# A change to a kernel

A Trainium2 kernel in raw Bass. Each change is traced through the code before it is run; then its result is given, and at the end why.

## The inputs

From the reference program:

~~~python
D_MODEL = 1024
BATCH = 1
SEQ = 1024
DEPTH = 2
EPS = 1e-6
D_ATT = D_MODEL // 2
D_HY = D_MODEL - D_ATT
ATT_HEADS = 4
ATT_V_DIM = D_ATT // ATT_HEADS
ATT_QK_DIM = ATT_V_DIM // 2
ROPE_DIM = ATT_QK_DIM // 4
ROPE_THETA = 500000.0
Q_BLOCK = 128
HY_SHORT_CONV = 3
HY_EMB_BANDS = 16
HY_EMB_DIM = 1 + 2 * HY_EMB_BANDS
HY_FILTER_FF = 64
HY_TARGET = 1e-2
HY_FAST_DECAY = 0.3
HY_SLOW_DECAY = 1.5
HY_MIN_DECAY = math.log(HY_TARGET) / HY_SLOW_DECAY
HY_MAX_DECAY = math.log(HY_TARGET) / HY_FAST_DECAY
IN_EVEN = 3 * D_ATT + 3 * D_HY
ML_HEADS = 4
ML_V_DIM = D_MODEL // ML_HEADS
ML_QK_DIM = ML_V_DIM // 2
ML_CHUNK = 128
SHORT_CONV = 3
ML_QK_W = 2 * ML_HEADS * ML_QK_DIM
IN_ODD = ML_QK_W + 2 * D_MODEL + 4 * ML_HEADS
N_GROUPS = 4
EXPERTS_PER_GROUP = 8
N_EXPERTS = N_GROUPS * EXPERTS_PER_GROUP
TOP_K = 2
D_EXPERT = D_MODEL // 2
MOE_BLOCK = 128
N_EVEN = (DEPTH + 1) // 2
N_ODD = DEPTH // 2
kernel_name = 'hybrid_diffattn_hyena_mlstm_hmoe_encoder'
~~~

The reference program's inputs, by name, type and shape:

~~~text
x: float32 [1, 1024, 1024]
mix_norm: float32 [2, 1024]
ffn_norm: float32 [2, 1024]
ev_w_in: float32 [1, 1024, 3072]
ev_q_norm: float32 [1, 64]
ev_k_norm: float32 [1, 64]
ev_lam_q1: float32 [1, 64]
ev_lam_k1: float32 [1, 64]
ev_lam_q2: float32 [1, 64]
ev_lam_k2: float32 [1, 64]
ev_subln: float32 [1, 128]
ev_hy_conv_w: float32 [1, 3, 1536]
ev_hy_conv_b: float32 [1, 1536]
ev_hy_f_w1: float32 [1, 33, 64]
ev_hy_f_b1: float32 [1, 64]
ev_hy_f_freq: float32 [1, 64]
ev_hy_f_w2: float32 [1, 64, 64]
ev_hy_f_b2: float32 [1, 64]
ev_hy_f_w3: float32 [1, 64, 1024]
ev_hy_skip: float32 [1, 512]
ev_w_out: float32 [1, 1024, 1024]
od_w_in: float32 [1, 1024, 3088]
od_conv_w: float32 [1, 3, 1024]
od_conv_b: float32 [1, 1024]
od_gate_b: float32 [1, 16]
od_out_norm: float32 [1, 1024]
od_w_out: float32 [1, 1024, 1024]
moe_wg: float32 [2, 1024, 4]
moe_bg: float32 [2, 4]
moe_we: float32 [2, 1024, 32]
moe_be: float32 [2, 32]
moe_w1: float32 [2, 32, 1024, 512]
moe_w3: float32 [2, 32, 1024, 512]
moe_w2: float32 [2, 32, 512, 1024]
~~~

## The kernel

This version passes the check below. Parts that the changes do not touch are left out, as marked.

~~~python
from contextlib import ExitStack
import numpy as np
import concourse.bass as bass
from concourse import mybir
F32 = mybir.dt.float32
F32R = mybir.dt.float32r
I32 = mybir.dt.int32
ALU = mybir.AluOpType
ACT = mybir.ActivationFunctionType
AX = mybir.AxisListType.X
P = 128
D = 1024
T = 1024
NT = T // P
# ... lines 15 to 26 left out
MH = 4
MV = 256
MVA = MV + 1
GROWS = 36
NEG = -1e30
KSCALE = 128 ** -0.5
NG = 4
# ... lines 34 to 52 left out
def build(nc, I, out):
    ctx = ExitStack()
    with ctx:
# ... lines 56 to 68 left out
        def take(n):
            assert n <= POOL, n
            return pool[:n]
# ... lines 72 to 79 left out
        def sb(stack, name, shape, dt=F32, side=None):
            return stack.enter_context(nc.sbuf_tensor(name, shape, dt, side=side))
# ... lines 82 to 96 left out
        psum = ctx.enter_context(nc.psum_tensor("psum", [P, 8, 512], F32))
# ... lines 98 to 128 left out
        def refill(sp, first, last, done, each):
            for n in range(first, last):
                if n + RING < S_END:
                    sp.wait_ge(done, each * (n - first + 1))
# ... lines 133 to 146 left out
        def first_norm(src, gain):
            (gain_in, squared, mean_ok, root_ok, recip_ok, xn_ok, tr_lo, tr_hi, copied_lo, copied_hi) = take(10)
            x_in = pool[10:10 + NT // 2]
            with ExitStack() as st:
# ... lines 151 to 158 left out
                with nc.Block() as block:
# ... lines 160 to 188 left out
                    def _(dve):
# ... lines 190 to 197 left out
                        nc.vector.reciprocal(rs[:], sd[:]).then_inc(recip_ok, 1)
                        dve.wait_ge(recip_ok, 1)
# ... lines 200 to 224 left out
        def attention_project(q, kH, kL, v):
            (proj, qk_read, squared, summed, mean_ok, root_ok, normed, turned, qk_moved, v_copied, tab_in,
             chain, x_high, x_rest, w_high, w_rest, k_rest) = take(17)
            with ExitStack() as st:
# ... lines 229 to 241 left out
                with nc.Block() as block:
# ... lines 243 to 279 left out
                    def _(act):
                        def split_w(c):
                            chunk_wait(act, S_ATT + c)
                            for half in range(2):
                                ks = slice(4 * half, 4 * half + 4)
                                nc.scalar.copy(wH[:, c % 2, ks, :], wide(S_ATT + c)[:, ks, :]).then_inc(w_high, 1)
                        def split_x(i):
                            if i < 3 * NT:
                                if i >= 2:
                                    act.wait_ge(proj, i - 1)
                                nc.scalar.copy(xH[:, i % 2, :, :], tile(i % NT)).then_inc(x_high, 1)
# ... lines 291 to 300 left out
                        for i in range(STEPS):
# ... lines 302 to 307 left out
                            nc.scalar.activation(stat[:, 1, i % 2, :], stat[:, 0, i % 2, :], ACT.Sqrt,
                                                 scale=(64.0 if i < NT else 1.0)).then_inc(root_ok, 1)
# ... lines 310 to 314 left out
                        for j in range(NT):
                            act.wait_ge(proj, STEPS + j + 1)
                            nc.scalar.copy(v[:, j, :], psum[:, (STEPS + j) % 4, :]).then_inc(v_copied, 1)
# ... lines 318 to 394 left out
        def attention(q, kH, kL, v, o):
            (scored, max_neg, expd, comb, turned_lo, turned_hi, wt_lo, wt_hi, summed, o_copied, lam_in, lam_ok,
             chain, q_high, q_rest) = take(15)
            with ExitStack() as st:
# ... lines 399 to 401 left out
                wT = sb(st, "attn_wT", [P, 2, NT, P])
# ... lines 403 to 414 left out
                with nc.Block() as block:
# ... lines 416 to 470 left out
                    def _(pool_e):
                        for i in range(STEPS):
                            h, j = divmod(i, NT)
                            b, piece = i % 2, q[:, h, j * P:(j + 1) * P]
                            if i >= 2:
                                pool_e.wait_ge(scored, 2 * i - 2)
                            nc.gpsimd.tensor_copy(qH[:, b, :], piece).then_inc(q_high, 1)
                            pool_e.wait_ge(q_high, i + 1)
# ... lines 479 to 522 left out
                    def _(act):
# ... lines 524 to 536 left out
                        def keep(i):
                            h, j = divmod(i, NT)
                            act.wait_ge(summed, i + 1)
                            nc.scalar.activation(o[:, j, h * DV:(h + 1) * DV], psum[:, OB, (i % 2) * DV:(i % 2 + 1) * DV],
                                                 ACT.Copy, scale=r[:, i, 0:1]).then_inc(o_copied, 1)
# ... lines 542 to 558 left out
        def head_norm(name, o, heads, width, gain, post, gate, yT):
# ... lines 560 to 564 left out
            with ExitStack() as st:
# ... lines 566 to 570 left out
                with nc.Block() as block:
# ... lines 572 to 582 left out
                    def _(act):
                        def squares(j):
                            if j >= 2:
                                act.wait_ge(squared, j - 1)
                            for h in range(heads):
                                cols = slice(h * width, (h + 1) * width)
# ... lines 589 to 608 left out
                    def _(dve):
# ... lines 610 to 619 left out
                        for j in range(NT):
# ... lines 621 to 625 left out
                            for h in range(heads):
                                cols = slice(h * width, (h + 1) * width)
# ... lines 628 to 630 left out
                            ins.then_inc(scaled, 1)
                    if gate is not None:
                        @block.gpsimd
                        def _(pool_e):
                            for j in range(NT):
                                pool_e.wait_ge(scaled, j + 1)
                                pool_e.wait_ge(gate_in[j % 2], 16 * (j // 2 + 1))
# ... lines 638 to 640 left out
                    def _(pe):
                        for j in range(NT):
                            pe.wait_ge(scaled if gate is None else gated, j + 1)
# ... lines 644 to 653 left out
        def out_phase(name, yT, yL, s0, xsrc, xdst, gain):
# ... lines 655 to 657 left out
            with ExitStack() as st:
# ... lines 659 to 667 left out
                dst = xdst.rearrange("(j p) d -> p j d", p=P)
                STEPS = 2 * NT
                with nc.Block() as block:
                    @block.sync
                    def _(sp):
# ... lines 673 to 675 left out
                        for j in range(NT):
                            sp.wait_ge(added, NT + j + 1)
                            sp.dma_start(dst[:, j, :], x_all[:, j, :]).then_inc(stored, 16)
# ... lines 679 to 692 left out
                    def _(act):
                        def split_w(c):
                            chunk_wait(act, s0 + c)
                            for half in range(2):
                                ks = slice(4 * half, 4 * half + 4)
                                nc.scalar.copy(wH[:, c, ks, :], wide(s0 + c)[:, ks, :]).then_inc(w_high, 1)
                        for j in range(NT):
                            js = slice(j * P, (j + 1) * P)
                            nc.scalar.copy(yH[:, :, js], yT[:, :, js]).then_inc(y_high, 1)
# ... lines 702 to 751 left out
                    def _(dve):
# ... lines 753 to 772 left out
                        for i in range(STEPS):
# ... lines 774 to 784 left out
                            nc.vector.reciprocal(rs[:, one], sd[:, one]).then_inc(recip_ok, 1)
                            dve.wait_ge(recip_ok, j + 1)
# ... lines 787 to 797 left out
        def hyena_project(z, yT, xnH, o, gain, post, hidden, consts):
# ... lines 799 to 801 left out
            with ExitStack() as st:
# ... lines 803 to 832 left out
                with nc.Block() as block:
# ... lines 834 to 844 left out
                    def _(pe):
                        def turn(j):
                            pe.wait_ge(scaled, j + 1)
# ... lines 848 to 882 left out
                    def _(act):
# ... lines 884 to 901 left out
                        def split_w(i):
                            if i < STEPS:
# ... lines 904 to 907 left out
                                nc.scalar.copy(wH[:, i % 2, :, :], block_of(wide, i)).then_inc(w_high, 1)
                        split_w(0)
                        for n in range(4):
                            nc.scalar.copy(xnH[x_piece(n)], xnT[x_piece(n)]).then_inc(x_high, 1)
# ... lines 912 to 935 left out
                    def _(dve):
# ... lines 937 to 961 left out
                        def scale(j):
                            dve.wait_ge(root_ok, j + 1)
                            dve.wait_ge(chain, did(nc.vector.reciprocal(rs[:, j, :], sd[:, j, :])))
# ... lines 965 to 968 left out
                            ins.then_inc(scaled, 1)
# ... lines 970 to 987 left out
                        for i in range(STEPS):
# ... lines 989 to 1001 left out
                            dst = (z[:, ct, :], a, yT[:, 4 + ct, :])[c]
# ... lines 1003 to 1018 left out
        def hyena_filter(z, zT, hidden, consts, hs, hd, hinv):
# ... lines 1020 to 1023 left out
            with ExitStack() as st:
                dec = sb(st, "hy_decay", [P, 2, 512])
                both_abs = sb(st, "hy_abs", [P, 2, 2, 512])
                size = sb(st, "hy_size", [P, 2, 512])
# ... lines 1028 to 1030 left out
                with nc.Block() as block:
# ... lines 1032 to 1064 left out
                    def _(act):
# ... lines 1066 to 1071 left out
                        for n in range(NT):
# ... lines 1073 to 1079 left out
                            if n == 0:
                                act.wait_ge(sized, 1)
                                nc.scalar.activation(total[0:1, :], hs[0:1, 0, :], ACT.Abs).then_inc(patched, 1)
                            if n % 2 == 0:
                                act.wait_ge(turned, n + 1)
                                nc.scalar.copy(zT[:, n, :], psum[:, 4, :]).then_inc(moved[0], 1)
                    @block.gpsimd
                    def _(pool_e):
                        pool_e.wait_ge(patched, 1)
                        for n in range(1, NT):
                            pool_e.wait_ge(sized, n + 1)
                            if n > 1:
                                pool_e.wait_ge(gathered_up, n - 1)
                            nc.gpsimd.tensor_tensor(total[:], total[:], size[:, n % 2, :], ALU.add).then_inc(gathered_up, 1)
                    @block.vector
                    def _(dve):
# ... lines 1096 to 1118 left out
                        nc.vector.reciprocal(hinv[:], psum[:, SUM + 1, 0:HC]).then_inc(row_ok, 1)
# ... lines 1120 to 1124 left out
        def hyena_forward(z, zT, hs, hd, Z):
# ... lines 1126 to 1128 left out
            with ExitStack() as st:
# ... lines 1130 to 1140 left out
                with nc.Block() as block:
# ... lines 1142 to 1171 left out
                    def _(act):
                        def keep(r, dst, rows=slice(None)):
                            act.wait_ge(done, r + 1)
                            nc.scalar.copy(dst, psum[rows, r % 8, :]).then_inc(copied, 1)
# ... lines 1176 to 1188 left out
                    def _(dve):
# ... lines 1190 to 1196 left out
                        for kt in range(NF):
# ... lines 1198 to 1202 left out
                            for s in range(4):
                                dst = acc if s == 0 else tmp
# ... lines 1205 to 1267 left out
        def router(layer, slots, slot_gate, ctrl):
            (tab_in, logit_ok, shifted, expd, picked, placed, marked, listed, chain, moved) = take(10)
            with ExitStack() as st:
# ... lines 1271 to 1286 left out
                gi = t("gi", [P, NT, NG])
# ... lines 1288 to 1318 left out
                with nc.Block() as block:
                    @block.sync
                    def _(sp):
                        for dst, src in ((wr, I["r_w"][layer]), (br, I["r_b"][layer].partition_broadcast(P)),
                                         (cst, I["c_router"].partition_broadcast(P)), (tok, I["c_tok"])):
                            sp.dma_start(dst[:], src).then_inc(tab_in, 16)
# ... lines 1325 to 1359 left out
                    def _(dve):
# ... lines 1361 to 1366 left out
                        def cols(a, n):
# ... lines 1368 to 1462 left out
        def experts(layer, slots, slot_gate, total):
# ... lines 1464 to 1468 left out
            with ExitStack() as st:
                nm = str(layer)
# ... lines 1471 to 1490 left out
                def first(e):
# ... lines 1492 to 1508 left out
                with nc.Block() as block:
# ... lines 1510 to 1539 left out
                    def _(pool_e):
                        def fetch(b, e):
                            if not (first(e) or second(e)):
                                pool_e.wait_ge(x_hi, e - 1)
                            nc.gpsimd.tensor_copy(idx[:, b:b + 1], slots[:, bass.ds(e, 1)]).then_inc(idx_ok, 1)
                            pool_e.wait_ge(idx_ok, e + 1)
                            pool_e.sem_inc(met, 1)
# ... lines 1547 to 1551 left out
                        def give(b, e):
                            if not first(e):
                                pool_e.wait_ge(given, gave + 16 * e)
                            nc.gpsimd.tensor_copy(yidx[:, b:b + 1], slots[:, bass.ds(e, 1)]).then_inc(yidx_ok, 1)
                            pool_e.wait_ge(yidx_ok, e + 1)
                            pool_e.wait_ge(y_moved, e + 1)
                            pool_e.sem_inc(met, 1)
# ... lines 1559 to 1563 left out
                        pool_e.wait_ge(blank, 1)
# ... lines 1565 to 1575 left out
                    def _(pe):
                        def product(banks, xh, xl, b, e, c, half, ks):
# ... lines 1578 to 1580 left out
                            for o, bank in enumerate(banks):
                                cols = slice(512 * o, 512 * o + 512)
# ... lines 1583 to 1588 left out
                            for o, bank in enumerate(banks):
                                cols = slice(512 * o, 512 * o + 512)
# ... lines 1591 to 1648 left out
                    def _(act):
                        def split(b, e, c, half):
# ... lines 1651 to 1655 left out
                            nc.scalar.copy(half_of(wH, b, e, c, half), raw(e, c, half)).then_inc(w_high, 1)
                        def move_x(e):
                            for half, turned in ((0, x_lo), (1, x_hi)):
                                act.wait_ge(turned, e + 1)
                                nc.scalar.copy(xgH[:, 4 * half:4 * half + 4, :], quarter(half)).then_inc(xh_ok, 1)
                        def store_y(b, e, at_e, c):
# ... lines 1662 to 1664 left out
                            nc.scalar.activation(y[:, b, :], psum[:, 5:7, :].rearrange("p a b -> p (a b)"), ACT.Copy,
                                                 scale=slot_gate[:, bass.ds(e, 1)]).then_inc(y_moved, 1)
# ... lines 1667 to 1671 left out
                        def move_hid(e):
                            act.wait_ge(h_turned, e + 1)
                            nc.scalar.copy(hidH[:], quarter(4)).then_inc(hh_ok, 1)
# ... lines 1675 to 1744 left out
        def overflow(layer, slots, slot_gate, ctrl, total):
# ... lines 1746 to 1750 left out
            with ExitStack() as st:
                nm = str(layer)
                idx = sb(st, "oidx" + nm, [P, 1], I32)
                xg = sb(st, "oxg" + nm, [P, D])
                xgT = sb(st, "oxgT" + nm, [P, KD, P])
                act_h = sb(st, "oact_h" + nm, [P, DE])
                hid = sb(st, "ohid" + nm, [P, DE])
                hidT = sb(st, "ohidT" + nm, [P, 4, P])
                y = sb(st, "oy" + nm, [P, D])
                w = sb(st, "ow" + nm, [P, 3, 4096])
# ... lines 1761 to 1769 left out
                with nc.Block() as block:
# ... lines 1771 to 1778 left out
                    def _(pool_e):
                        nc.gpsimd.memset(xg[:], 0.0).then_inc(blank, 1)
                        pool_e.wait_ge(blank, 1)
                        def one(i):
                            nc.gpsimd.tensor_copy(idx[:], slots[:, bass.ds(i + NE, 1)]).then_inc(idx_ok, 1)
                            pool_e.wait_ge(idx_ok, i + 1)
                            pool_e.sem_inc(met, 1)
                            pool_e.indirect_dma_start(
# ... lines 1787 to 1790 left out
                            pool_e.wait_ge(ye_lo, i + 1)
                            pool_e.wait_ge(ye_hi, i + 1)
                            pool_e.sem_inc(met, 1)
                            pool_e.indirect_dma_start(
# ... lines 1795 to 1797 left out
                        run(pool_e, one)
                    @block.tensor
                    def _(pe):
                        def one(i):
# ... lines 1802 to 1814 left out
                            ins.then_inc(h_ok, 1)
# ... lines 1816 to 1831 left out
                    def _(act):
                        def one(i):
                            act.wait_ge(x_turned, i + 1)
                            nc.scalar.copy(xgT[:, 0:4, :], quarter(0)).then_inc(xt_lo, 1)
                            act.wait_ge(h_ok, i + 1)
                            nc.scalar.activation(act_h[:], psum[:, 2, :], ACT.Silu).then_inc(silu_ok, 1)
                            act.wait_ge(y_ok, i + 1)
                            nc.scalar.activation(y[:, 0:512], psum[:, 5, :], ACT.Copy,
                                                 scale=slot_gate[:, bass.ds(i + NE, 1)]).then_inc(ye_lo, 1)
# ... lines 1841 to 1856 left out
        def renorm(src, gain):
            (gain_in, squared, mean_ok, root_ok, recip_ok, xn_ok, tr_lo, tr_hi, copied_lo, copied_hi) = take(10)
            x_in = pool[10:10 + NT]
            with ExitStack() as st:
# ... lines 1861 to 1866 left out
                with nc.Block() as block:
# ... lines 1868 to 1874 left out
                    def _(act):
# ... lines 1876 to 1881 left out
                        def move(j):
                            act.wait_ge(tr_lo, j + 1)
                            nc.scalar.copy(xnT[:, 0:4, j * P:(j + 1) * P],
# ... lines 1885 to 1896 left out
                    def _(dve):
# ... lines 1898 to 1909 left out
                        for j in range(NT):
                            one = slice(j, j + 1)
                            dve.wait_ge(root_ok, j + 1)
                            nc.vector.reciprocal(rs[:, one], sd[:, one]).then_inc(recip_ok, 1)
                            if j + 1 < NT:
                                mean(j + 1)
                            dve.wait_ge(recip_ok, j + 1)
# ... lines 1917 to 1937 left out
        def moe(layer, total):
            with ExitStack() as m:
                nm = str(layer)
                slots = sb(m, "slots" + nm, [P, NBLKP], I32)
                slot_gate = sb(m, "slot_gate" + nm, [P, NBLKP])
                ctrl = sb(m, "ctrl" + nm, [P, 17], I32)
# ... lines 1944 to 1947 left out
        def ml_project_qk(qkT, G, xnH):
            (proj, padded, convolved, silued, weights_in, edges, evac, chain, x_high, x_rest, w_high, w_rest,
             gate_high, gate_rest) = take(14)
            with ExitStack() as st:
# ... lines 1952 to 1966 left out
                with nc.Block() as block:
# ... lines 1968 to 1998 left out
                    def _(act):
                        def split_w(i):
                            if i < CONV:
# ... lines 2002 to 2005 left out
                                nc.scalar.copy(wH[:, i % 2, :, :], block_of(wide, i)).then_inc(w_high, 1)
                        def silu(i):
                            act.wait_ge(convolved, i + 1)
                            nc.scalar.activation(qkT[:, i, :], acc[:, i % 2, :], ACT.Silu).then_inc(silued, 1)
                        split_w(0)
                        for n in range(4):
                            nc.scalar.copy(xnH[x_piece(n)], xnT[x_piece(n)]).then_inc(x_high, 1)
                        split_w(1)
                        act.wait_ge(weights_in, 48)
                        nc.scalar.copy(gwH[:], gw[:]).then_inc(gate_high, 1)
                        for i in range(CONV):
# ... lines 2017 to 2019 left out
                            nc.scalar.copy(up[:, i % 2, 1:T + 1],
# ... lines 2021 to 2026 left out
                        for j in range(NT):
                            act.wait_ge(proj, CONV + j + 1)
                            nc.scalar.copy(G[:, j, :], psum[:, j, 0:4 * GROWS]).then_inc(evac, 1)
# ... lines 2030 to 2064 left out
        def ml_project_vo(vA, xnH):
            (proj, evac, staged0, staged1, edges, w_high, w_rest) = take(7)
            staged = (staged0, staged1)
            with ExitStack() as st:
                so = sb(st, "ml_sigmoid_o", [P, 2, MV])
                wH = sb(st, "w_high_vo", [P, 2, KD, MV], F32R)
                C0 = S_ML + 2
                HEADS = 2 * MH
                STEPS, O0 = HEADS * NT, MH * NT
                def columns(w, n):
                    return w(C0 + n // 2)[:, :, (n % 2) * MV:(n % 2 + 1) * MV]
                with nc.Block() as block:
# ... lines 2077 to 2080 left out
                    def _(pe):
                        for s in range(STEPS):
# ... lines 2083 to 2088 left out
                            for k in range(KD):
                                last = split_product(psum[:, s % 8, 0:MV], (xnH[:, k, js], xnL[:, k, js]),
# ... lines 2091 to 2094 left out
                    def _(act):
                        def split_w(n):
                            if n < HEADS:
# ... lines 2098 to 2101 left out
                                nc.scalar.copy(wH[:, n % 2, :, :], columns(wide, n)).then_inc(w_high, 1)
# ... lines 2103 to 2105 left out
                        for s in range(STEPS):
                            n, j = divmod(s, NT)
                            act.wait_ge(proj, s + 1)
                            bank = psum[:, s % 8, 0:MV]
                            if s < O0:
                                nc.scalar.copy(vA[:, j, n, 0:MV], bank).then_inc(evac, 1)
                            else:
# ... lines 2113 to 2117 left out
                                act.dma_start(so_d[j * P:(j + 1) * P, (n - MH) * MV:(n - MH + 1) * MV], so[:, b, :]
# ... lines 2119 to 2124 left out
                    def _(dve):
                        nc.vector.memset(vA[:, :, :, MV:MVA], 1.0).then_inc(edges, 1)
# ... lines 2127 to 2131 left out
        def ml_gates(G, cols, colb, apr, qkT, kn):
            (bias_in, rows_ok, shifted, sized, expd, logd, ready, powered, turned, moved, flipped, diag_ok,
             chain, k_turned, k_moved) = take(15)
            with ExitStack() as st:
# ... lines 2136 to 2144 left out
                with nc.Block() as block:
# ... lines 2146 to 2149 left out
                    def _(pe):
                        for gate in range(2):
                            for c in range(NT):
                                dst = psum[0:GROWS, 2 * gate + c // 4, (c % 4) * P:(c % 4 + 1) * P]
                                o = 2 * GROWS * gate
                                nc.tensor.matmul(dst, G[:, c, o:o + GROWS], ident[:], start=True, stop=False)
                                last = nc.tensor.matmul(dst, G[:, NT - 1 - c, o + GROWS:o + 2 * GROWS], flip[:],
                                                        start=False, stop=True)
                        last.then_inc(rows_ok, 1)
                        for j in range(NT):
                            if j >= 2:
                                pe.wait_ge(k_moved, j - 1)
                            for h in range(MH):
                                last = nc.tensor.transpose(psum[:, 4 + j % 2, h * P:(h + 1) * P],
                                                           qkT[:, 4 + h, j * P:(j + 1) * P], ident[:])
# ... lines 2165 to 2175 left out
                        nc.tensor.matmul(psum[:, 7, 0:160], flip[:], cols[:, :, :, 32:36],
# ... lines 2177 to 2182 left out
                    def _(act):
# ... lines 2184 to 2186 left out
                        nc.scalar.activation(KW, KW, ACT.Exp, scale=-1.0).then_inc(expd, 1)
                        act.wait_ge(expd, 1)
                        nc.scalar.activation(KW, KW, ACT.Ln, bias=1.0).then_inc(logd, 1)
                        for j in range(NT):
                            act.wait_ge(k_turned, j + 1)
                            nc.scalar.copy(kn[:, j, :], psum[:, 4 + j % 2, :]).then_inc(k_moved, 1)
# ... lines 2193 to 2195 left out
                        nc.scalar.activation(ENM, ENM, ACT.Exp, scale=-1.0).then_inc(powered, 1)
                        nc.scalar.activation(KW, KW, ACT.Exp).then_inc(powered, 1)
                    @block.vector
                    def _(dve):
# ... lines 2200 to 2224 left out
                        did(V.tensor_tensor(chunked(WI), mst[:, 0:NT].unsqueeze(2).broadcast_to([GROWS, NT, P]),
# ... lines 2226 to 2229 left out
                        V.tensor_tensor(ap[:].unsqueeze(2), mst[:, 0:NT].unsqueeze(2), last, ALU.subtract
# ... lines 2231 to 2233 left out
                        V.tensor_tensor(dg[:], ap[:].unsqueeze(2).broadcast_to([GROWS, NT, GROWS]),
                                        ident[0:GROWS, 0:GROWS].unsqueeze(1).broadcast_to([GROWS, NT, GROWS]),
                                        ALU.mult).then_inc(diag_ok, 1)
                        dve.wait_ge(turned, 1)
                        flat = cols[:].rearrange("p q c g -> p (q c g)")
                        for b in range(3):
                            n = min(14, 5 * NT - 14 * b) * GROWS
                            V.tensor_copy(flat[:, b * 14 * GROWS:b * 14 * GROWS + n], psum[:, 4 + b, 0:n]
                                          ).then_inc(moved, 1)
                        dve.wait_ge(flipped, 1)
                        dve.wait_ge(moved, 3)
                        step(V.tensor_copy(colb[:], psum[:, 7, 0:160].rearrange("p (q c h) -> p q c h", q=5, c=NT)))
                        did(V.tensor_scalar(cols[:, 1, :, :], cols[:, 1, :, :], KSCALE, None, ALU.mult))
                        did(V.tensor_scalar(colb[:, 1, :, :], colb[:, 1, :, :], KSCALE, None, ALU.mult))
                        dve.wait_ge(flipped, 2)
# ... lines 2249 to 2266 stand in the diff
                STATED = UNITS - 2 * MH
                def unit(u):
                    c, gi = divmod(u, 2 * MH)
                    d, h = divmod(gi, MH)
                    n = NT - 1 - c if d else c
                    col = (lambda q: colb[:, q, c, h:h + 1]) if d else (lambda q: cols[:, q, c, h:h + 1])
                    return c, d, h, gi, n, col
                with nc.Block() as block:
                    @block.tensor
                    def _(pe):
                        def scores(u):
                            c, d, h, gi, n, col = unit(u)
                            b = SB[u % 3]
# ... lines 2280 to 2286 stand in the diff
                                pe.wait_ge(c_ok, u - 2 * MH + 1)
                                if u - 2 * MH >= 1:
                                    pe.wait_ge(t_ok, u - 2 * MH)
                                nc.tensor.matmul(psum[:, QB, 0:MVA], qkT[:, h, t], C[:, gi, :],
                                                 start=True, stop=True).then_inc(qc_ok, 1)
                        def values(u):
                            c, d, h, gi, n, col = unit(u)
                            b = u % 2
                            pe.wait_ge(scw_ok, u + 1)
                            if u >= 2:
                                pe.wait_ge(num_ok, u - 1)
                            nc.tensor.matmul(psum[:, 4 + b, 0:MVA], scw[:, b, :], vA[:, n, h, :],
                                             start=True, stop=True).then_inc(v_ok, 1)
                            if u < STATED:
                                pe.wait_ge(kw_ok, u + 1)
                                if u >= 2:
                                    pe.wait_ge(c_ok, u - 1)
                                nc.tensor.matmul(psum[:, 6 + b, 0:MVA], kw[:, b, :], vA[:, n, h, :],
                                                 start=True, stop=True).then_inc(cc_ok, 1)
                        scores(0)
                        scores(1)
                        for u in range(UNITS):
                            if u + 2 < UNITS:
                                scores(u + 2)
                            values(u)
                    @block.scalar
                    def _(act):
                        def inter(u):
                            c, d, h, gi, n, col = unit(u)
                            if c:
                                act.wait_ge(qc_ok, u - 2 * MH + 1)
                                if u - 2 * MH >= 3:
                                    act.wait_ge(num_ok, u - 2)
                                nc.scalar.activation(t1[:, u % 3, :], psum[:, QB, 0:MVA], ACT.Copy,
# ... lines 2321 to 2345 stand in the diff
                        did = Tally(chain)
                        def exponent(u):
                            c, d, h, gi, n, col = unit(u)
                            dve.wait_ge(s_ok, u + 1)
                            if u >= 2:
                                dve.wait_ge(w_ok, u - 1)
                            V.scalar_tensor_tensor(out=e0[:, u % 2, :], in0=psum[:, SB[u % 3], P:2 * P], scalar=col(0),
# ... lines 2353 to 2376 stand in the diff
                                    V.scalar_tensor_tensor(out=C[:, gi, :], in0=C[:, gi, :],
                                                           scalar=apr[:, c, 32 * d + h:32 * d + h + 1],
                                                           in1=psum[:, 6 + b, 0:MVA], op0=ALU.mult, op1=ALU.add
# ... lines 2380 to 2400 stand in the diff
                                exponent(u + 1)
                            weigh(u)
                            if u:
                                finish(u - 1)
                        finish(UNITS - 1)
                end_phase()
        first_norm(I["x"], I["mix_norm"][0, :])
        with ExitStack() as mixer:
            with ExitStack() as att:
                q = sb(att, "q_turned", [P, AH, T], side="right")
                kH = sb(att, "k_high", [P, AH, T], F32R, side="right")
                kL = sb(att, "k_rest", [P, AH, T], F32R, side="right")
                v = sb(att, "v_att", [P, NT, 512], side="right")
                attention_project(q, kH, kL, v)
                yT, yL = sb_pair(mixer, "yT", [P, KD, T])
                o = yT[:, 4:8, :].rearrange("p k t -> p (k t)").rearrange("p (j c) -> p j c", j=NT)
                attention(q, kH, kL, v, o)
            with ExitStack() as hy:
                z = sb(hy, "z", [P, HC, T])
                hinv = sb(hy, "hinv", [P, HC])
                with ExitStack() as filt:
# ... lines 2422 to 2429 left out
                    hs, hd = both[:, 0:NT, :], both[:, NT:2 * NT, :]
                    hyena_filter(z, zT, hidden, consts, hs, hd, hinv)
                Z = sb(hy, "Z", [P, 4, NF, 512])
                hyena_forward(z, zT, hs, hd, Z)
                hyena_inverse(z, zT, Z, hinv, yT)
            out_phase("0", yT, yL, S_OUT0, I["x"], xs, I["ffn_norm"][0, :])
        moe(0, xs)
        renorm(xs, I["mix_norm"][1, :])
        hs = xnT[:].rearrange("p k t -> p (k t)").rearrange("p (j c) -> p j c", j=NT)
        with ExitStack() as ml:
            qkT = sb(ml, "ml_qkT", [P, 8, T])
            G = sb(ml, "ml_G", [P, NT, 4 * GROWS])
            with ExitStack() as proj:
                xnH = sb(proj, "xn_high1", [P, KD, T], F32R, side="right")
                ml_project_qk(qkT, G, xnH)
                vA = sb(ml, "ml_v", [P, NT, MH, MVA])
                ml_project_vo(vA, xnH)
            kn = sb(ml, "ml_k", [P, NT, 512])
            cols = sb(ml, "ml_cols", [P, 5, NT, GROWS])
# ... lines 2449 to 2455 stand in the diff
            out_phase("1", yT, yL, S_OUT1, xs, out, I["ffn_norm"][1, :])
        moe(1, out)
        if phases[0] >= LAST_PHASE[0]:
            with nc.Block() as block:
                @block.sync
                def _(sp):
                    for n in range(RING):
                        sp.wait_ge(chunk_in[n], 16 * issued[n])
def constants():
    f = np.float32
    i = np.arange(P)
    c = {
        "c_ident": np.eye(P, dtype=f),
        "c_flip": np.ascontiguousarray(np.eye(P, dtype=f)[::-1]),
        "c_ones": np.ones((P, P), f),
        "c_upper": (i[:, None] < i[None, :]).astype(f),
# ... lines 2472 to 2495 left out
    cs = [tabs[0][0], tabs[1][0], tabs[0][1].copy(), tabs[1][1].copy()]
# ... lines 2497 to 2560 left out
~~~

## The check

Each version is built for the chip and then run in the instruction-level simulator with its race detector on. The run must end, and the outputs must be finite and agree with the reference within bounds. A version can fail by a data race, a semaphore race, a deadlock, NaN or inf, wrong values, a read of memory that it has not written, or a refusal by the build. The simulator fills memory that was never written with NaN and refuses most reads of bytes that still belong to an earlier tile.

## Change 1, to the kernel above

~~~diff
--- before.py
+++ after.py
@@ -2249,18 +2249,17 @@
                         did(V.tensor_copy(apr[:], psum[:, 4, 0:NT * GROWS].rearrange("p (c g) -> p c g", c=NT)))
                 end_phase()
         @phase
-        def ml_scan(qkT, kn, vA, cols, colb, apr, hs):
+        def ml_scan(qkT, kn, vA, cols, colb, apr, hs, G):
             (s_ok, qc_ok, v_ok, cc_ok, e_ok, w_ok, scw_ok, t_ok, num_ok, h_ok, c_ok, kw_ok, den_ok,
-             chain, recip_ok) = take(15)
+             chain, recip_ok, kept, scaled_ok, added_ok) = take(18)
             with ExitStack() as st:
                 C = sb(st, "ml_state", [P, 2 * MH, MVA])
-                e0 = sb(st, "ml_exponent", [P, 2, P])
-                wT = sb(st, "ml_weight", [P, 2, P])
-                scw = sb(st, "ml_scores", [P, 2, P])
-                kw = sb(st, "ml_kw", [P, 2, P])
+                small = G[:].rearrange("p j c -> p (j c)")[:, 0:8 * P].rearrange("p (n b s) -> p n b s", n=4, b=2)
+                e0, wT, scw, kw = (small[:, n] for n in range(4))
                 t1 = sb(st, "ml_inter", [P, 3, MVA])
-                num = sb(st, "ml_num", [P, 2, MVA])
-                den = sb(st, "ml_den", [P, 2, 2])
+                num = sb(st, "ml_num", [P, 4, MVA])
+                den = sb(st, "ml_den", [P, 2, 2, 2])
+                kq = sb(st, "ml_kq", [P, NT, MH, P])
                 UNITS = NT * 2 * MH
                 SB, QB = (0, 1, 3), 2
                 FIRST = UNITS // 2
@@ -2280,7 +2279,10 @@
                             t = slice(n * P, (n + 1) * P)
                             if u >= 3:
                                 pe.wait_ge(scw_ok, u - 2)
-                            nc.tensor.matmul(psum[:, b, 0:P], qkT[:, 4 + h, t], qkT[:, h, t], start=True, stop=True)
+                                if u - 3 < FIRST:
+                                    pe.wait_ge(kept, u - 2)
+                            if u < FIRST:
+                                nc.tensor.matmul(psum[:, b, 0:P], qkT[:, 4 + h, t], qkT[:, h, t], start=True, stop=True)
                             nc.tensor.matmul(psum[:, b, P:2 * P], col(4).broadcast_to([P, P]), ident[:],
                                              start=True, stop=True).then_inc(s_ok, 1)
                             if c:
@@ -2321,25 +2323,46 @@
                                                      scale=col(1)).then_inc(t_ok, 1)
                         def scaled(u):
                             c, d, h, gi, n, col = unit(u)
-                            act.wait_ge(recip_ok, u + 1)
-                            nc.scalar.activation(hs[:, n, h * MV:(h + 1) * MV], num[:, u % 2, 0:MV], ACT.Copy,
-                                                 scale=den[:, u % 2, 1:2]).then_inc(h_ok, 1)
+                            act.wait_ge(recip_ok, u // 2 + 1)
+                            nm = num[:, u % 4, 0:MV]
+                            nc.scalar.activation(hs[:, n, h * MV:(h + 1) * MV] if u < FIRST else nm, nm, ACT.Copy,
+                                                 scale=den[:, (u // 2) % 2, 1, u % 2:u % 2 + 1]
+                                                 ).then_inc(h_ok if u < FIRST else scaled_ok, 1)
                         for u in range(UNITS):
+                            if u < FIRST:
+                                c, d, h, gi, n, col = unit(u)
+                                act.wait_ge(s_ok, u + 1)
+                                nc.scalar.copy(kq[:, n, h, :], psum[:, SB[u % 3], 0:P]).then_inc(kept, 1)
+                            if u + 1 < UNITS:
+                                inter(u + 1)
                             act.wait_ge(e_ok, u + 1)
                             if u >= 2:
                                 act.wait_ge(scw_ok, u - 1)
                             nc.scalar.activation(wT[:, u % 2, :], e0[:, u % 2, :], ACT.Exp).then_inc(w_ok, 1)
-                            inter(u)
-                            if 2 <= u < FIRST + 2:
-                                scaled(u - 2)
+                            if u >= 4:
+                                scaled(u - 4)
+                        for u in range(UNITS - 4, UNITS):
+                            scaled(u)
                     @block.gpsimd
                     def _(pool_e):
-                        for u in range(STATED):
+                        def add(u):
                             c, d, h, gi, n, col = unit(u)
-                            if u >= 2:
-                                pool_e.wait_ge(cc_ok, u - 1)
-                            nc.gpsimd.tensor_scalar(kw[:, u % 2, :], kn[:, n, h * P:(h + 1) * P], col(3), None,
-                                                    ALU.mult).then_inc(kw_ok, 1)
+                            dst = hs[:, n, h * MV:(h + 1) * MV]
+                            if u == FIRST:
+                                pool_e.wait_ge(h_ok, FIRST)
+                            pool_e.wait_ge(scaled_ok, u - FIRST + 1)
+                            nc.gpsimd.tensor_tensor(dst, dst, num[:, u % 4, 0:MV], ALU.add).then_inc(added_ok, 1)
+                        for u in range(UNITS):
+                            if u < STATED:
+                                c, d, h, gi, n, col = unit(u)
+                                if u >= 2:
+                                    pool_e.wait_ge(cc_ok, u - 1)
+                                nc.gpsimd.tensor_scalar(kw[:, u % 2, :], kn[:, n, h * P:(h + 1) * P], col(3), None,
+                                                        ALU.mult).then_inc(kw_ok, 1)
+                            if u - 4 >= FIRST:
+                                add(u - 4)
+                        for u in range(UNITS - 4, UNITS):
+                            add(u)
                     @block.vector
                     def _(dve):
                         V = nc.vector
@@ -2353,24 +2376,31 @@
                                                    in1=(cap_b if d else cap_f)[:], op0=ALU.add, op1=ALU.min
                                                    ).then_inc(e_ok, 1)
                         def weigh(u):
+                            c, d, h, gi, n, col = unit(u)
                             dve.wait_ge(w_ok, u + 1)
                             if u >= 2:
                                 dve.wait_ge(v_ok, u - 1)
-                            V.scalar_tensor_tensor(out=scw[:, u % 2, :], in0=psum[:, SB[u % 3], 0:P], scalar=KSCALE,
-                                                   in1=wT[:, u % 2, :], op0=ALU.mult, op1=ALU.mult
+                            if u >= FIRST:
+                                dve.wait_ge(kept, FIRST)
+                            V.scalar_tensor_tensor(out=scw[:, u % 2, :],
+                                                   in0=psum[:, SB[u % 3], 0:P] if u < FIRST else kq[:, n, h, :],
+                                                   scalar=KSCALE, in1=wT[:, u % 2, :], op0=ALU.mult, op1=ALU.mult
                                                    ).then_inc(scw_ok, 1)
                         def finish(u):
                             c, d, h, gi, n, col = unit(u)
                             b = u % 2
                             dve.wait_ge(v_ok, u + 1)
-                            if 2 <= u < FIRST + 2:
-                                dve.wait_ge(h_ok, u - 1)
+                            if u >= 4:
+                                if u - 4 < FIRST:
+                                    dve.wait_ge(h_ok, u - 3)
+                                else:
+                                    dve.wait_ge(added_ok, u - 3 - FIRST)
                             if c:
                                 dve.wait_ge(t_ok, u - 2 * MH + 1)
-                                V.tensor_tensor(num[:, b, :], t1[:, u % 3, :], psum[:, 4 + b, 0:MVA], ALU.add
+                                V.tensor_tensor(num[:, u % 4, :], t1[:, u % 3, :], psum[:, 4 + b, 0:MVA], ALU.add
                                                 ).then_inc(num_ok, 1)
                             else:
-                                V.tensor_copy(num[:, b, :], psum[:, 4 + b, 0:MVA]).then_inc(num_ok, 1)
+                                V.tensor_copy(num[:, u % 4, :], psum[:, 4 + b, 0:MVA]).then_inc(num_ok, 1)
                             if u < STATED:
                                 dve.wait_ge(cc_ok, u + 1)
                                 if c:
@@ -2380,21 +2410,22 @@
                                                            ).then_inc(c_ok, 1)
                                 else:
                                     V.tensor_copy(C[:, gi, :], psum[:, 6 + b, 0:MVA]).then_inc(c_ok, 1)
-                            dve.wait_ge(num_ok, u + 1)
-                            q = num[:, b, MV:MVA]
-                            V.scalar_tensor_tensor(out=den[:, b, 0:1], in0=q, scalar=-1.0, in1=q, op0=ALU.mult,
-                                                   op1=ALU.max).then_inc(den_ok, 1)
-                            dve.wait_ge(den_ok, u + 1)
-                            dve.wait_ge(chain, did(V.tensor_scalar(den[:, b, 0:1], den[:, b, 0:1], col(2), None,
-                                                                   ALU.max)))
-                            V.reciprocal(den[:, b, 1:2], den[:, b, 0:1]).then_inc(recip_ok, 1)
-                            if c >= NT // 2:
-                                dst = hs[:, n, h * MV:(h + 1) * MV]
-                                dve.wait_ge(recip_ok, u + 1)
-                                first = (NT - 1 - c) * 2 * MH + (1 - d) * MH + h
-                                dve.wait_ge(h_ok, first + 1)
-                                V.scalar_tensor_tensor(out=dst, in0=num[:, b, 0:MV], scalar=den[:, b, 1:2],
-                                                       in1=dst, op0=ALU.mult, op1=ALU.add).then_inc(h_ok, 1)
+                            if b:
+                                g = (u // 2) % 2
+                                q = num[:, 2 * g:2 * g + 2, MV:MVA]
+                                size = den[:, g, 0, :].unsqueeze(2)
+                                floor = (colb if d else cols)[:, 2, c, h - 1:h + 1].unsqueeze(2)
+                                dve.wait_ge(num_ok, u + 1)
+                                V.scalar_tensor_tensor(out=size, in0=q, scalar=-1.0, in1=q, op0=ALU.mult,
+                                                       op1=ALU.max).then_inc(den_ok, 1)
+                                dve.wait_ge(den_ok, u // 2 + 1)
+                                dve.wait_ge(chain, did(V.tensor_tensor(size, size, floor, ALU.max)))
+                                if u >= 5:
+                                    if u - 4 < FIRST:
+                                        dve.wait_ge(h_ok, u - 3)
+                                    else:
+                                        dve.wait_ge(scaled_ok, u - 3 - FIRST)
+                                V.reciprocal(den[:, g, 1, :], den[:, g, 0, :]).then_inc(recip_ok, 1)
                         exponent(0)
                         for u in range(UNITS):
                             if u + 1 < UNITS:
@@ -2449,7 +2480,7 @@
             colb = sb(ml, "ml_colb", [P, 5, NT, MH])
             apr = sb(ml, "ml_decay", [P, NT, GROWS])
             ml_gates(G, cols, colb, apr, qkT, kn)
-            ml_scan(qkT, kn, vA, cols, colb, apr, hs)
+            ml_scan(qkT, kn, vA, cols, colb, apr, hs, G)
         with ExitStack() as ml:
             yT, yL = sb_pair(ml, "yT1", [P, KD, T])
             head_norm("ml", hs, MH, MV, I["od_out_norm"], 1.0, so_d, yT)
~~~

### Trace

1. Hunks in order.
- Signature and buffers: `G` is passed in; `take(18)` adds `kept`, `scaled_ok`, `added_ok`; `e0, wT, scw, kw` become views of `G`; `num` gets 4 slots; `den` becomes [P,2,2,2]; `kq` [P,NT,MH,P] is new.
- `scores`: the QK matmul runs only for u < FIRST; new wait on `kept`.
- ACT: `scaled` covers all units with lag 4, in place for u ≥ FIRST; new copy of PSUM `SB[u % 3]` columns 0:P into `kq`; `inter(u + 1)` moves before the Exp.
- GpSimd: new `add(u)` into `hs`.
- DVE `weigh`: reads `kq` for u ≥ FIRST, after `kept`.
- DVE `finish`: slot u % 4, denominators in pairs, the DVE add into `hs` is removed.
- The call passes `G`.
Constants: UNITS = 64, FIRST = 32, STATED = 56, SB = (0,1,3), QB = 2.

2. Room. `G` has 8·144 = 1152 columns and the view takes 1024. `G` was last read in `ml_gates`, which closes with `end_phase()`, and each view is written before it is read. SBUF changes by +16384 (`kq`), +2056 (`num`), +16 (`den`) and −4096, about +14 KiB. The total cannot be formed because the global allocations are left out. `POOL` is left out too. The largest printed `take` so far is 17, and `renorm` slices `pool[10:10 + NT]`, which reaches index 17 only if the pool holds 18.

3. Is `kq` complete and right? Units 0..31 have c = 0..3. Forward units cover n = 0..3 and backward units n = 7..4, for all four heads, so every (n, h) is written once. The product `qkT[:, 4 + h, t]`, `qkT[:, h, t]` depends only on n and h. `dve.wait_ge(kept, FIRST)` precedes the first read at u = 32.

4. PE overwrite of a score bank. At u = 3, `scores` waits for `scw_ok` ≥ 1 and `kept` ≥ 1, which is copy 0 from bank 0. At u = 34 it waits for `kept` ≥ 32, copy 31. From u = 35 on, the bank's only reader is `exponent(u - 3)`, which precedes the Exp and therefore `scw_ok` ≥ u−2. TensorE writes are kept apart from both readers.

5. Do ACT and DVE read one score bank together? Unit 0, bank 0:
- ACT: `act.wait_ge(s_ok, u + 1)`, then `nc.scalar.copy(kq[:, n, h, :], psum[:, SB[u % 3], 0:P])`.
- DVE: `dve.wait_ge(s_ok, u + 1)`, then `scalar_tensor_tensor(... in0=psum[:, SB[u % 3], P:2 * P] ...)`.
Both are released by `s_ok` = 1, and both cover all 128 partitions of bank 0. `exponent` waits only on `s_ok` and `w_ok` ≥ u−1. The copy does not wait on `e_ok`, because `act.wait_ge(e_ok, u + 1)` comes after it. For u = 1 (bank 1), the copy follows Exp(0), while `exponent(1)` needs only `s_ok` ≥ 2, so they are unordered again. At u = 31 (bank 1), `exponent(31)` waits `w_ok` ≥ 30, Exp(29), which says nothing about copy 31. The Trainium skill, "PSUM — Partial Sum Buffer", states that any two engines on one bank and quadrant at once raise a collision error, reads against reads and disjoint columns included. Before the change ACT read only bank QB in this phase. Finding: an unordered bank conflict on units 0..31.

6. A second pair exists on the same bank. `weigh(u)` reads columns 0:P after `w_ok` ≥ u+1, the completion of Exp(u), which ACT issues after copy u. `weigh` has no wait on `kept` for u < FIRST. The `w_ok` wait and ACT's queue order put copy u before `weigh(u)`, so this pair is ordered and adds no fault.

7. `inter(u + 1)` moved. `inter(0)` is never called, and c = 0 there does nothing. `inter(8)` waits for `qc_ok` ≥ 1 from `scores(8)`, issued on PE trip 6, which needs `scw_ok` ≥ 6, `kept` ≥ 6 and `c_ok` ≥ 1. None of these needs ACT trip 7. In general `scores(u + 1)` needs `scw_ok` ≥ u−1 and `t_ok` from `inter(u)`, both earlier. The wait `num_ok` ≥ u−1 needs `finish(u - 2)`, on DVE trip u−1 after `weigh(u - 1)`, which needs Exp(u−1), already issued. `finish(u - 2)` waits for `scaled(u - 6)`, from ACT trip u−2. The `t1` slot of `inter(11)` is 2, last read by `finish(8)`, covered by `num_ok` ≥ 9. The chain has no cycle.

8. `scaled(u - 4)` on ACT trip u waits for `recip_ok` ≥ (u−4)//2+1. On trip 4 this is `finish(1)`, on DVE trip 2. `finish(4)` waits for `h_ok` ≥ 1, from `scaled(0)` on ACT trip 4, which follows Exp(4). `finish(4)` runs on DVE trip 5, and ACT trip 4 does not need it. The tail `scaled(62)` and `scaled(63)` waits for `recip_ok` = 32 from `finish(63)`, which waits for `added_ok` ≥ 28, `add(59)`, on GpSimd trip 63. That needs `scaled_ok` ≥ 28, from ACT trip 63. All counts are reachable.

9. GpSimd order. `add(32)` on trip 36 waits for `h_ok` ≥ 32 and `scaled_ok` ≥ 1, from ACT trips 35 and 36. The next `kw(37)` feeds `values(37)`. ACT trip 36 needs `scores(37)`, issued before `values(35)`, so nothing waits backwards. The operands `hs` and `num` are SBUF, which is legal for GpSimd. Each `hs` block is written once in the first half and added once in the second, and `h_ok` ≥ 32 orders the two.

10. `num` slots. Slot u % 4 is rewritten in `finish(u)` after `h_ok` ≥ u−3 or `added_ok` ≥ u−3−32. At u = 35 it waits `h_ok` ≥ 32, and at u = 36 `added_ok` ≥ 1. The DVE read of column MV in `finish(u - 3)` or `finish(u - 4)` precedes the reciprocal, which precedes the awaited `scaled`. ACT's in-place write touches columns 0:MV only and follows `recip_ok`, hence `num_ok`.

11. `den` pairs. At u = 1, g = 0 and slots 0,1; at u = 3, g = 1 and slots 2,3; these match u % 4. For odd u, h is 1 or 3, so `h - 1:h + 1` stays in one direction and chunk, and both operands have shape [P,2,1]. The reciprocal at u = 5 overwrites `den[:, 0, 1, :]` after `h_ok` ≥ 2, which is `scaled(1)`. At u = 37 it waits `scaled_ok` ≥ 2, unit 33. The rewrite of `den[:, g, 0]` at u follows the slot wait of step 10, which lies downstream of the reciprocal at u−4.

12. Weighing. Counts, indices and values close, and no deadlock was found. Space and pool size rest on unseen lines and show no printed fault. The fault left is step 5: the copy into `kq` and `exponent(u)` read one PSUM bank with no order between them, from unit 0 on. The forecast is a data race reported as a bank conflict. A pass would follow only if the detector let two readers share a bank.

Verdict before the run: it fails with a data race (chance of passing: 30 in 100).

### Result

The version failed with a data race.

~~~text
PsumBankConflict: PSUM bank conflict (core 0): Activation READ(psum) and the earlier DVE READ(psum) both use PSUM bank 0, partitions 0-31, and nothing orders them: the earlier instruction is DVE instruction #1249 and engine Activation is only synchronized with DVE instructions through #1248.
Prior Instruction I-13281 : DVE TensorScalarPtr wait:S[phase_sem0]>=1 out=[dt.float32@ml_G_set:[[1152, 128], [1, 128]]] in=[dt.float32@psum_set+128:[[4096, 128], [1, 128]], dt.float32@ml_cols_set:[[1440, 128], [1, 1]], dt.float32@cap_f_set:[[128, 128], [1, 128]]] op0=AluOpType.add reverse0=False op1=AluOpType.min reverse1=False apply_transpose=False is_tensor_scalar_addr=False is_scalar_tensor_tensor=True is_tensor_tensor_scan=False negate_second_output=False  update:S[phase_sem4]++1
Current Instruction I-12555 : ACT TensorCopy wait:S[phase_sem0]>=1 out=[dt.float32@ml_kq_set:[[4096, 128], [1, 128]]] in=[dt.float32@psum_set:[[4096, 128], [1, 128]]]  update:S[phase_sem15]++1
~~~

## Trying a fix

Step 5 found this: Activation's read is `nc.scalar.copy(kq[:, n, h, :], ...)`, DVE #1249 is `exponent(0)`, and both wait only for `phase_sem0` (`s_ok`) ≥ 1 on bank 0. The copy needs `e_ok`; an explicit `kept` wait also orders the `weigh(u)` read of step 6.

~~~diff
--- before.py
+++ after.py
@@ -2333,4 +2333,5 @@
                                 c, d, h, gi, n, col = unit(u)
                                 act.wait_ge(s_ok, u + 1)
+                                act.wait_ge(e_ok, u + 1)
                                 nc.scalar.copy(kq[:, n, h, :], psum[:, SB[u % 3], 0:P]).then_inc(kept, 1)
                             if u + 1 < UNITS:
@@ -2381,6 +2382,5 @@
                             if u >= 2:
                                 dve.wait_ge(v_ok, u - 1)
-                            if u >= FIRST:
-                                dve.wait_ge(kept, FIRST)
+                            dve.wait_ge(kept, min(u + 1, FIRST))
                             V.scalar_tensor_tensor(out=scw[:, u % 2, :],
                                                    in0=psum[:, SB[u % 3], 0:P] if u < FIRST else kq[:, n, h, :],
~~~

`exponent(u)` now completes before copy u, and copy u before `weigh(u)`; `scores(u + 3)` already waits for both readers. No cycle follows: `exponent(u)` stands on DVE trip u−1 and needs only `s_ok` ≥ u+1 and Exp(u−2), both issued without copy u. No buffer or semaphore is added. The remaining risk is a second fault, in the paired denominators or the GpSimd adds, that the first one hid; their counts close. Chance of passing: 86 in 100.

The patched version passed the check.

The run confirms that the patched version passes, with no second fault showing (it was not run on a chip). The `e_ok` wait cures the reported pair. The changed `kept` wait in `weigh(u)` was not tested alone and is not proven necessary. For u < FIRST the patch gives up letting the copy, and for u = 7 to 9 also `inter(u + 1)`, start before `exponent(u)` completes. Putting the copy below the existing `e_ok` wait would leave `inter(u + 1)` free of that wait.

## Why change 1 failed

The rule comes from the Trainium skill, "PSUM — Partial Sum Buffer": two engines must not use one bank and quadrant at once, even two readers of disjoint columns. Before the change DVE was the only reader of the score banks, and `pe.wait_ge(scw_ok, u - 2)` kept TensorE's next write behind its reads.

A chip could meet this fault too. The same skill page reports a collision error for overlapping readers and says that they mostly get wrong data. At unit 0 one increment releases both reads, so overlap is likely there (not run on a chip).

The trace in hindsight. Step 5 decided it: it named the copy into `kq` and the read in `exponent`, on the bank that the message reports. That step holds.

Step 2 rested on left-out lines for `POOL` and the space total. The run settles both, since the version built with `take(18)` and `kq`. The result also settles the doubt of step 12: the detector does not let two readers share a bank unordered.

The second pair of step 6, the copy against `weigh(u)`, has an explicit `kept` wait in the patched version. Whether the checker would have reported it without that wait was not run. The pass also bears out the counts of steps 7 to 11, with the two waits as patched.

To carry over. When a change adds an access to a PSUM bank that another engine also uses in the same quadrant, check that a wait, or a chain of waits through other instructions, puts one access after the completion of the other. A shared wait on the producing matmul does not order them, and disjoint columns do not help.
